# A change to a kernel

A Trainium2 kernel in Tile for eight cores. Each change is traced through the code before it is run; then its result is given, and at the end why.

## The inputs

From the reference program:

~~~python
D_MODEL = 1024
BATCH = 1
SEQ = 1024
DEPTH = 1
DEC_BATCH = 1
DEC_SEQ = 512
PAST_LEN = 128
HEAD_DIM = 128
N_Q_HEADS = 8
N_KV_HEADS = 2
GROUP = N_Q_HEADS // N_KV_HEADS
Q_WIDTH = N_Q_HEADS * HEAD_DIM
KV_WIDTH = N_KV_HEADS * HEAD_DIM
WINDOW = 128
BLOCK = 128
ROT_DIM = HEAD_DIM // 4
ROPE_THETA = 500000.0
NEG_BIG = -1e30
LRU_WIDTH = 1280
LRU_BLOCKS = 10
LRU_BLOCK_DIM = LRU_WIDTH // LRU_BLOCKS
CONV_WIDTH = 4
CONV_PAD_LEFT = 2
LRU_C = 8.0
N_DIRS = 2
D_FF = ((8 * D_MODEL // 3 + 255) // 256) * 256
EPS = 1e-6
IN_WIDTH = Q_WIDTH + 2 * KV_WIDTH + 2 * LRU_WIDTH + 2 * D_MODEL
kernel_name = "hybrid_swa_rglru_parallel_encoder"
_drawn_inputs = setup_float32
def setup_float32(seed: int = 0) -> dict:
    key = jax.random.key(0)
    ks = jax.random.split(key, 24)
    f32 = jnp.float32
    def nrm(k, shape, fan_in):
        return jax.random.normal(k, shape, f32) * (fan_in ** -0.5)
    def gain(k):
        return 1.0 + 0.05 * jax.random.normal(k, (DEPTH, D_MODEL), f32)
    a0 = jax.random.uniform(ks[12], (DEPTH, N_DIRS, LRU_WIDTH), f32, 0.9, 0.999)
    sig = a0 ** (1.0 / LRU_C)
    lam = jnp.log(sig) - jnp.log1p(-sig)
    return {
        "x_prompt": jax.random.normal(ks[0], (BATCH, SEQ, D_MODEL), f32),
        "x_sample": jax.random.normal(ks[1], (DEC_BATCH, DEC_SEQ, D_MODEL), f32),
        "norm_mix_pre": gain(ks[2]),
        "w_in": nrm(ks[3], (DEPTH, D_MODEL, IN_WIDTH), D_MODEL),
        "attn_sink": 0.5 * jax.random.normal(ks[4], (DEPTH, N_Q_HEADS), f32),
        "conv_w": nrm(ks[5], (DEPTH, CONV_WIDTH, LRU_WIDTH), CONV_WIDTH),
        "conv_b": 0.02 * jax.random.normal(ks[6], (DEPTH, LRU_WIDTH), f32),
        "lru_w_a": nrm(ks[7], (DEPTH, N_DIRS, LRU_BLOCKS, LRU_BLOCK_DIM, LRU_BLOCK_DIM), LRU_BLOCK_DIM),
        "lru_b_a": 0.02 * jax.random.normal(ks[8], (DEPTH, N_DIRS, LRU_WIDTH), f32),
        "lru_w_i": nrm(ks[9], (DEPTH, N_DIRS, LRU_BLOCKS, LRU_BLOCK_DIM, LRU_BLOCK_DIM), LRU_BLOCK_DIM),
        "lru_b_i": 0.02 * jax.random.normal(ks[10], (DEPTH, N_DIRS, LRU_WIDTH), f32),
        "lru_lambda": lam,
        "w_attn_proj": nrm(ks[13], (DEPTH, Q_WIDTH, D_MODEL), Q_WIDTH),
        "w_rec_proj": nrm(ks[14], (DEPTH, LRU_WIDTH, D_MODEL), LRU_WIDTH),
        "w_out": nrm(ks[15], (DEPTH, D_MODEL, D_MODEL), D_MODEL),
        "norm_mix_post": gain(ks[16]),
        "norm_ffn_pre": gain(ks[17]),
        "w_ffn_in": nrm(ks[18], (DEPTH, D_MODEL, 2 * D_FF), D_MODEL),
        "w_ffn_out": nrm(ks[19], (DEPTH, D_FF, D_MODEL), D_FF),
        "norm_ffn_post": gain(ks[20]),
    }
def setup_float32(seed=0):
    import zlib
    import numpy as np
    out = dict(_drawn_inputs(seed))
    spreads = {}
    factors = {'attn_sink': 8.0, 'lru_b_a': 8.0, 'lru_b_i': 8.0}
    for name, (base, spread) in spreads.items():
        noise = np.random.default_rng([zlib.crc32(name.encode()), seed]).standard_normal(out[name].shape)
        drawn = base * np.exp(spread * noise) if base else spread * noise
        out[name] = __import__('jax').numpy.asarray(drawn.astype(out[name].dtype))
    for name, factor in factors.items():
        out[name] = (out[name] * factor).astype(out[name].dtype)
    return out
def setup_inputs():
    return {k: jnp.asarray(v).astype(jnp.bfloat16) for k, v in setup_float32(0).items()}
~~~

## The kernel

This version passes the check below. Parts that the changes do not touch are left out, as marked.

~~~python
import numpy as np
import ml_dtypes
import concourse.bass as bass
import concourse.tile as tile
from concourse import mybir
from concourse.kernels.custom_comms.operand import DstId, remote_transfer
from concourse.libnrt import (
    PhysicalAddress,
    TRN2_NUM_CORES_PER_NODE,
    get_dma_mask_from_physical,
    logical_to_physical_core_id,
)
BF = mybir.dt.bfloat16
# ... lines 14 to 16 left out
AX = mybir.AxisListType
# ... lines 18 to 20 left out
NP, NS = 128, 64
NT = NP + NS
NC_ = NT + 6
NX = NC_ - 3
HD = 128
NQ, NKV = 8, 2
LB = 10
# ... lines 28 to 37 left out
def _tables():
# ... lines 39 to 43 left out
    tab = np.zeros((8, 128, 1), np.float32)
    for c in range(8):
        pos = np.concatenate([c * NP + np.arange(NP), c * NS + np.arange(NS)])
# ... lines 47 to 49 left out
        q = c * NP + np.arange(NP)[:, None]
        k = (c - 1) * NP + np.arange(384)[None, :]
# ... lines 52 to 55 left out
        tab[c] = 1
        if c == 0:
            tab[c, 1:3, 0] = 0
            tab[c, 68:70, 0] = 0
        if c == 7:
            tab[c, 0, 0] = 0
            tab[c, 67, 0] = 0
# ... lines 63 to 66 left out
    ident = np.eye(128, dtype=np.float32)
    cst = np.concatenate([ident, rot, np.ones((128, 128), np.float32)], axis=1).astype(bf)
# ... lines 69 to 71 left out
    return trig, msk.astype(bf), tab, cst, fold
def kernel(tc, ins, outs):
    from contextlib import ExitStack
    with ExitStack() as ctx:
        ctx.enter_context(tc.manual_schedule())
        _kernel(ctx, tc, ins, outs)
def _kernel(ctx, tc, ins, outs):
    nc = tc.nc
    V, A, G, T, S = nc.vector, nc.scalar, nc.gpsimd, nc.tensor, nc.sync
# ... lines 81 to 86 left out
    pc = ctx.enter_context(tc.sbuf_pool(name="persist", bufs=1))
# ... lines 88 to 90 left out
    pa = pa_cm.__enter__()
    def bank(name, dt=F32):
        return ps.tile([128, 512] if dt is F32 else [128, 1024], dt, name=name, tag="bank")
    def keep_warm(b, n):
        for _ in range(n):
            T.matmul(b[:, 0:128], wz[:], wz[:], start=True, stop=True)
    def wtile(name):
        return pw.tile([128, 5120], BF, name=name, tag="w")
    wz = pc.tile([128, 128], BF, name="wz")
    V.memset(wz[:], 0.0)
    pid_s = S.partition_id()
    pid_v = V.partition_id()
    pid_g = G.partition_id()
    pid_t = T.partition_id()
    xp = ins["x_prompt"][0]
# ... lines 106 to 113 stand in the diff
    prm2 = pa.tile([32, 128], BF, name="prm2")
    tab = pa.tile([128, 1], F32, name="tab")
    trig = pa.tile([32, 2, NT], F32, name="trig")
    msk = pa.tile([128, 704], BF, name="msk")
    sink = pa.tile([128, 12], BF, name="sink")
    ident, rot, ones = cst[:, 0:128], cst[:, 128:256], cst[:, 256:384]
    mskp, msks = msk[:, 0:384], msk[:, 384:704]
    wt0 = wtile("wrx0")
    wt1 = wtile("wrx1")
    wrx = [t[:].rearrange("p (k c) -> p k c", k=8) for t in (wt0, wt1)]
# ... lines 124 to 134 stand in the diff
    A.preload_act_table_set("natural_log_exp_and_others")
    def prow(dst, r0, ap, n):
# ... lines 137 to 149 stand in the diff
    def late_loads():
        G.dma_start(out=msk[:], in_=t_msk[bass.ds(pid_g, 1), :, :].rearrange("o p f -> (o p) f"))
        sk = ins["attn_sink"]
        G.dma_start(out=sink[:, 0:8], in_=sk[0].partition_broadcast(128))
        for h in range(2):
            G.dma_start(
                out=sink[64 * h : 64 * h + 64, 8:12],
                in_=sk[0].rearrange("(g h) -> h g", h=2)[h].partition_broadcast(64),
            )
    prow(prm2, 0, ins["norm_mix_post"][0].rearrange("(b p) -> b p", p=128), 8)
    prow(prm2, 8, ins["norm_ffn_pre"][0].rearrange("(b p) -> b p", p=128), 8)
    def stream(name, src, n, c0, w):
# ... lines 162 to 164 left out
        for k in range(0, n, step):
            e = min(n, k + step)
            S.dma_start(out=v[:, k:e, :], in_=src[:, k:e, c0 : c0 + w])
        return v
    wlru_t = wtile("wlru")
    wlru = wlru_t[:].rearrange("p (g n c) -> p g n c", g=2, n=20)
    lsrc = [ins["lru_w_a"][0].rearrange("d n c e -> c (d n) e"), ins["lru_w_i"][0].rearrange("d n c e -> c (d n) e")]
    for i in range(2):
        for d in range(2):
            S.dma_start(out=wlru[:, i, 10 * d : 10 * d + 10], in_=lsrc[i][:, 10 * d : 10 * d + 10])
# ... lines 175 to 177 left out
    eps1 = pc.tile([128, 3], F32, name="eps1")
# ... lines 179 to 181 left out
    ssx = pa.tile([128, 2], F32, name="ssx")
    V.memset(ssx[:], 1.0)
    every = pa.tile([128, 12, KVF], BF, name="every")
    own = every[:, bass.ds(pid_v + 2, 1), :].rearrange("p o c -> p (o c)")
    V.memset(every[:, 0:2], 0.0)
    V.memset(every[:, 10:12], 0.0)
    V.memset(own[64:128, 384:640], 0.0)
    carry = [pa.tile([128, 2, LB, 2], F32, name=f"carry{d}") for d in range(2)]
# ... lines 190 to 192 left out
    def arms(engines):
        node = TRN2_NUM_CORES_PER_NODE
        for arm in tc.SwitchCoreId(engines, n=4 * node):
# ... lines 196 to 201 left out
            yield rank, to
    def neighbours():
        near, far = every[:, 2:10, :], every[:, 2:10, 256:640]
        for rank, to in arms([mybir.EngineType.Pool]):
            for o in (-1, 1, -2, 2):
                p = (rank + o) % 8
                part = near if abs(o) == 1 else far
                ids, mask = to(p)
                cc1.remote_dma_fused(
                    [
                        remote_transfer(
                            dst_ids=ids,
                            dma_engine_mask=mask,
                            remote_sem=cc1.sems[0].sem,
                            src=part[:, rank, :],
                            dst=part[:, rank, :],
                        )
                    ]
                )
        cc1.wait_inc(cc1.sems[0], 8 * 4, acquire=[every[:]])
    def gather(i, out, src):
        inc = cc1.remote_dma_broadcast_einops(out, src, remote_sem=cc1.sems[i], repeat="R p f -> S p R f")
        cc1.wait_inc(cc1.sems[i], inc, acquire=[out])
# ... lines 225 to 271 stand in the diff
        for k in ks:
            for b in range(5):
                T.matmul(
                    banks[b // 2][:, (b % 2) * NC_ : (b % 2 + 1) * NC_],
                    wrx[g][:, k, 128 * b : 128 * b + 128],
                    hT[:, k, :],
                    start=(k == 0 and b % 2 == 0),
                    stop=(k == 7 and (b % 2 == 1 or b == 4)),
                    skip_group_check=True,
                )
    def xr_evac(g, banks):
        for i in range(3):
# ... lines 284 to 294 stand in the diff
        for j in range(n):
            b = 5 * g + 2 * i + j
            for t in range(4):
                T.matmul(
                    pb[:, j * NX : (j + 1) * NX], diag[:, b, t, :], xr[:, b, t : t + NX], start=t == 0, stop=t == 3
                )
        for j in range(n):
            b = 5 * g + 2 * i + j
            V.tensor_scalar(
                out=xc[:, b, :],
                in0=pb[:, j * NX : (j + 1) * NX],
                scalar1=par[:, 40 + b : 41 + b],
# ... lines 307 to 343 stand in the diff
    def proj2(w, c0, rhs, n, nk=KT):
        b = bank("proj")
        for j in range(2):
            for k in range(nk):
                T.matmul(
                    b[:, j * n : (j + 1) * n],
                    w[:, k, c0 + 128 * j : c0 + 128 * j + 128],
# ... lines 351 to 355 left out
    def proj_steps(w, c0, rhs, n, done, nk=KT):
        b = bank("proj")
        for j in range(2):
            for k in range(nk):
                T.matmul(
                    b[:, j * n : (j + 1) * n],
                    w[:, k, c0 + 128 * j : c0 + 128 * j + 128],
# ... lines 363 to 366 left out
                if k % 4 == 3:
                    yield
        done(b[:, 0 : 2 * n].rearrange("p (j c) -> p j c", j=2))
    def rope_mm(dst):
        r = bank("rot")
        T.matmul(r[:, 0 : 2 * NT], rot, dst, start=True, stop=True)
        return r[0:32, 0 : 2 * NT].rearrange("p (j c) -> p j c", j=2)
    def rope_ew(dst, rv, E=None):
        E = E or G
        t1 = pa.tile([32, 2, NT], F32, name="rope1", bufs=1)
        t2 = pa.tile([32, 2, NT], F32, name="rope2", bufs=3)
        E.tensor_tensor(out=t1[:], in0=dst[0:32], in1=trig[:, 0, :].unsqueeze(1).to_broadcast([32, 2, NT]), op=ALU.mult)
        V.tensor_tensor(out=t2[:], in0=rv, in1=trig[:, 1, :].unsqueeze(1).to_broadcast([32, 2, NT]), op=ALU.mult)
        E.tensor_tensor(out=dst[0:32], in0=t1[:], in1=t2[:], op=ALU.add)
    kT = pa.tile([128, 2, NT], BF, name="kT")
    qT = pa.tile([128, NQ, NT], BF, name="qT", tag="xr")
# ... lines 383 to 403 stand in the diff
    first, last = (FI, LA), (LA, FI)
    fl = lambda t: t[:].rearrange("p b c -> p (b c)")
    rev = lambda d, ap: ap if d == 0 else ap[:, ::-1]
    lg, av = tr, asq
    def loga(d, g):
        (V if g and d else G).tensor_tensor(
            out=lg[d][:, 5 * g : 5 * g + 5, :],
            in0=tr[d][:, 5 * g : 5 * g + 5, :],
            in1=c8[:, 10 * d + 5 * g : 10 * d + 5 * g + 5].unsqueeze(2).to_broadcast([128, 5, NX]),
            op=ALU.mult,
# ... lines 414 to 422 stand in the diff
        else:
            G.tensor_tensor(out=tr[d][:], in0=av[d][:], in1=av[d][:], op=ALU.mult)
    def q_rope(i):
        dst = qT[:, 2 * i : 2 * i + 2, :]
        rope_ew(dst, rope_mm(dst))
        G.tensor_copy(out=qTs[:, 2 * i : 2 * i + 2, :], in_=qT[:, 2 * i : 2 * i + 2, NP:NT])
    wrg = [stream(f"wrg{i}", wk, 8, O_RG + 640 * i, 640) for i in range(2)]
    gl = pa.tile([128, LB, NT], BF, name="gl", tag="hT")
    rgb = {}
    def rg(i):
        b = bank("rg")
        for j in range(2):
            n = 2 * i + j
            for k in range(KT):
                T.matmul(
                    b[:, j * NT : (j + 1) * NT],
                    wrg[n // 5][:, k, 128 * (n % 5) : 128 * (n % 5) + 128],
                    hTm[:, k, :],
                    start=k == 0,
                    stop=k == 7,
                )
# ... lines 444 to 453 stand in the diff
    nmx = pa.tile([128, 12], F32, name="nmx")
    den = pa.tile([128, 12], F32, name="den")
    esk = pa.tile([128, 12], F32, name="esk")
    sms = [pa.tile([128, 384], F32, name=f"sm{i}", tag="sm", bufs=5) for i in range(12)]
    pm = [pa.tile([128, 384], BF, name=f"p{i}") for i in range(12)]
    wlen = lambda i: 384 if i < 8 else 320
    kw = every[:, bass.ds(pid_t + 1, 3), :]
    kws = every[:, bass.ds(pid_t, 5), :]
    sbank = {}
    def scores(i):
        n = wlen(i)
        b = sbank[i] = bank("sc")
        if i < 8:
            kvh = i // 4
            T.matmul(b[:, 0:384], qT[:, i, 0:NP], kw[:, :, 128 * kvh : 128 * kvh + 128], start=True, stop=True)
        else:
            g = i - 8
            kvh = g // 2
            T.matmul(
                b[:, 0:320],
                qTs[:, 2 * g : 2 * g + 2, :].rearrange("p h c -> p (h c)"),
                kws[:, :, 256 + 64 * kvh : 256 + 64 * kvh + 64],
                start=True,
                stop=True,
            )
    def rowmax(lo, hi):
        for i in range(lo, hi):
            n = wlen(i)
            V.tensor_tensor_reduce(
                out=sms[i][:, 0:n],
                in0=sbank[i][:, 0:n],
                in1=(mskp if i < 8 else msks),
                op0=ALU.add,
                op1=ALU.max,
                scale=scale,
                scalar=sinkf[:, i : i + 1],
                accum_out=mx[:, i : i + 1],
            )
        c = slice(lo, hi)
        V.tensor_scalar(out=nmx[:, c], in0=mx[:, c], scalar1=-1.0, scalar2=None, op0=ALU.mult)
        V.tensor_tensor(out=esk[:, c], in0=sinkf[:, c], in1=mx[:, c], op=ALU.subtract)
    def exps(lo, hi):
        c = slice(lo, hi)
        for i in range(lo, hi):
            n = wlen(i)
# ... lines 499 to 514 stand in the diff
    cH = [pa.tile([128, 20, 9], F32, name=f"cH{d}") for d in range(2)]
    cA = [pa.tile([128, 20, 9], F32, name=f"cA{d}") for d in range(2)]
    f3 = lambda t: t[:].rearrange("p s r -> p (s r)")
    for d in range(2):
        G.memset(cH[d][:, :, 0:1], 0.0)
        G.memset(cA[d][:, :, 0:1], 0.0)
    sg = [pc.tile([128, KT, NT], BF, name=nm) for nm in ("ga", "gr")]
# ... lines 522 to 524 left out
    def gates(m, i, j):
        if j == 0:
            wgate(m, i)
        z = proj2(wg[m, i], 256 * j, hTm, NT)
        A.activation(sg[m][:, 4 * i + 2 * j : 4 * i + 2 * j + 2, :], z, AF.Tanh, scale=0.5)
    def sqroot(d):
        A.activation(beta[d][:], tr[d][:], AF.Sqrt, bias=eps1[:, 2:3], scale=-(1.0 - 2.0**-22))
    def gated(d):
        V.tensor_tensor(out=ix[d][:], in0=ti[d][:], in1=xc[:], op=ALU.mult)
    def carry_exp(d):
        A.activation(carry[d][:, 0], carry[d][:, 0], AF.Exp)
    def drive(d):
        V.tensor_copy(out=a0[d][:], in_=first[d](av[d]))
        V.memset(first[d](av[d]), 0.0)
    def drive_mul(d):
        (V, G)[d].tensor_tensor(out=ix[d][:], in0=ix[d][:], in1=beta[d][:], op=ALU.mult)
    def local(d):
        V.tensor_tensor_scan(
            out=rev(d, fl(h0[d])), data0=rev(d, fl(av[d])), data1=rev(d, fl(ix[d])), initial=0.0, op0=ALU.mult, op1=ALU.add
        )
        V.tensor_copy(out=carry[d][:, 1], in_=last[d](h0[d]))
    def send(d):
        gather(1 + d, cev[d][:], carry[d][:].rearrange("p a b s -> p (a b s)"))
    def final(d):
# ... lines 549 to 551 left out
        V.tensor_copy(out=cA[d][:, :, 1:9], in_=ev[:, 0])
        V.tensor_copy(out=cH[d][:, :, 1:9], in_=ev[:, 1])
        V.tensor_tensor_scan(out=f3(cH[d]), data0=f3(cA[d]), data1=f3(cH[d]), initial=0.0, op0=ALU.mult, op1=ALU.add)
        off = pid_v if d == 0 else (pid_v * 7 + 7) % 8
        hv = cH[d][:, :, bass.ds(off, 1)].rearrange("p (b s) o -> p b (s o)", s=2)
        V.tensor_tensor(out=a0[d][:], in0=a0[d][:], in1=hv, op=ALU.mult)
        V.tensor_tensor(out=first[d](ix[d]), in0=first[d](ix[d]), in1=a0[d][:], op=ALU.add)
    rec = pc.tile([128, LB, NT], BF, name="rec")
    def final_scan(d, g=None):
        sl = slice(0, LB) if g is None else slice(5 * g, 5 * g + 5)
        f = lambda t: t[:, sl, :].rearrange("p b c -> p (b c)")
        V.tensor_tensor_scan(
            out=rev(d, f(hl[d])), data0=rev(d, f(av[d])), data1=rev(d, f(ix[d])), initial=0.0, op0=ALU.mult, op1=ALU.add
        )
    def rec_out(g):
        sl = slice(5 * g, 5 * g + 5)
        for (lo, n), s0 in zip(((0, NP), (NP, NS)), (0, 131)):
            V.tensor_tensor(
                out=rec[:, sl, lo : lo + n], in0=hl[0][:, sl, s0 : s0 + n], in1=hl[1][:, sl, s0 : s0 + n], op=ALU.add
            )
        V.tensor_tensor(out=rec[:, sl], in0=rec[:, sl], in1=gl[:, sl], op=ALU.mult)
    attnT = pc.tile([128, NQ, NT], BF, name="attnT")
    pts = {}
    def tr_prompt(g):
        pp = pm[4 * g : 4 * g + 4]
        pT = pts[g] = pa.tile([128, 3, 4, 128], BF, name="pT", tag=("xc", "pT")[g])
        for kb in range(3):
            tb = bank("tp")
            for h in range(4):
                T.matmul(
                    tb[:, 128 * h : 128 * h + 128],
                    pp[h][:, 128 * kb : 128 * kb + 128],
                    dg[4 * g + h][:],
                    start=True,
                    stop=True,
                )
            A.activation(pT[:, kb], tb[:].rearrange("p (h c) -> p h c", h=4), AF.Copy)
    def pv_prompt(g):
        pT = pts[g]
        o = bank("pv")
        for kb in range(3):
            vw = every[:, bass.ds(pid_t + (1 + kb), 1), 640 + 128 * g : 768 + 128 * g].rearrange("p o c -> p (o c)")
            T.matmul(o[:], vw, pT[:, kb], start=kb == 0, stop=kb == 2)
        A.activation(attnT[:, 4 * g : 4 * g + 4, 0:NP], o[:].rearrange("p (h c) -> p h c", h=4), AF.Copy)
    def tr_sample(g):
        pp = pm[8 + 2 * g : 10 + 2 * g]
        pTs = pts[2 + g] = pa.tile([64, 5, 2, 128], BF, name="pTs", tag=("pTs", "pT")[g])
        for k0, kn in ((0, 2), (2, 2), (4, 1)):
            tb = bank("ts")
            v = tb[0:64, 0 : 256 * kn].rearrange("p (k h c) -> p k h c", k=kn, h=2)
            for kb in range(kn):
                for h in range(2):
                    T.matmul(
                        v[:, kb, h],
                        pp[h][:, 64 * (k0 + kb) : 64 * (k0 + kb) + 64],
                        dg[8 + 2 * g + h][:],
# ... lines 608 to 614 stand in the diff
        for kb in range(5):
            vw = every[0:64, bass.ds(pid_t + kb, 1), 384 + 128 * g : 512 + 128 * g].rearrange("p o c -> p (o c)")
            T.matmul(o[:, 0:256], vw, pTs[:, kb], start=kb == 0, stop=kb == 4)
# ... lines 618 to 648 stand in the diff
            if k % 4 == 3:
                yield
        V.tensor_copy(out=own[0:64, 384:640], in_=vs[0:64, 0:256])
        neighbours()
    def q_steps(i):
        def done(z):
            V.tensor_copy(out=qT[:, 2 * i : 2 * i + 2, :], in_=z)
        yield from proj_steps(wqs[i // 2], 256 * (i % 2), hTm, NT, done)
    def qs(lo, hi):
        for i in range(lo, hi):
# ... lines 659 to 763 stand in the diff
    final_scan(1, 0)
    rec_out(0)
    cc1_cm.__exit__(None, None, None)
    pa_cm.__exit__(None, None, None)
    pf = ctx.enter_context(tc.sbuf_pool(name="phase_c", bufs=1, reuse_waits="tile"))
    rows = lambda ap: ap.rearrange("(k p) c -> p k c", p=128)
    mg = pf.tile([128, KT, NT], BF, name="mg")
    for i in range(2):
        w = stream(f"wap{i}", rows(ins["w_attn_proj"][0]), 8, 512 * i, 512)
        for j in range(2):
            z = proj2(w, 256 * j, attnT, NT)
            sl = slice(4 * i + 2 * j, 4 * i + 2 * j + 2)
            V.scalar_tensor_tensor(out=mg[:, sl], in0=sg[0][:, sl], scalar=1.0, in1=z, op0=ALU.add, op1=ALU.mult)
    wrp = [stream(f"wrp{i}", rows(ins["w_rec_proj"][0]), 10, 512 * i, 512) for i in range(2)]
    rpb = [bank(f"rp{j}") for j in range(4)]
    for gi, g in enumerate((1, 0)):
        for j in range(4):
            for jj in range(2):
                for k in range(5 * g, 5 * g + 5):
                    c0 = 256 * (j % 2) + 128 * jj
                    T.matmul(
                        rpb[j][:, jj * NT : (jj + 1) * NT],
                        wrp[j // 2][:, k, c0 : c0 + 128],
# ... lines 787 to 791 left out
    for j in range(4):
# ... lines 793 to 795 left out
        V.scalar_tensor_tensor(out=mt[:], in0=sg[1][:, sl], scalar=1.0, in1=z, op0=ALU.add, op1=ALU.mult)
        V.tensor_tensor(out=mg[:, sl], in0=mg[:, sl], in1=mt[:], op=ALU.add)
    A.preload_act_table_set("natural_log_exp_and_others")
    def rstd_of(name, sums, n, eps_col, scale=1.0 / D):
        lg = pc.tile([128, n], F32, name=name + "_ln", tag="rs_ln")
        r = pc.tile([128, n], F32, name=name)
        A.activation(lg[:], sums, AF.Ln, bias=eps1[:, eps_col : eps_col + 1], scale=scale)
        A.activation(r[:], lg[:], AF.Exp, scale=-0.5)
# ... lines 804 to 810 left out
    for k in range(KT):
        G.tensor_scalar(out=xTw[:, k], in0=xT[:, k], scalar1=par2[:, 8 + k : 9 + k], scalar2=None, op0=ALU.mult)
    SC, PC = slice(NP, NT), slice(0, NP)
    width = {id(SC): NS, id(PC): NP}
    wo = [stream(f"wo{i}", rows(ins["w_out"][0]), 8, 512 * i, 512) for i in range(2)]
    def colsum(t, c):
        n = width[id(c)]
        b = bank("cs")
        for k in range(8):
            T.matmul(b[:, 0:n], ones, t[:, k, c], start=k == 0, stop=k == 7)
        return b[:, 0:n]
    def wo_evac(z, m, c):
        nm = m.stop - m.start
        A.activation(sq1[:, m, c], z, AF.Square)
        V.tensor_tensor(
            out=yT[:, m, c], in0=z, in1=par2[:, m].unsqueeze(2).to_broadcast([128, nm, width[id(c)]]), op=ALU.mult
        )
    def x1_mul(c, r1, lo, hi):
        V.tensor_tensor(
            out=yT[:, lo:hi, c],
            in0=yT[:, lo:hi, c],
            in1=r1[:].unsqueeze(1).to_broadcast([128, hi - lo, width[id(c)]]),
            op=ALU.mult,
        )
    def x1_add(c, lo, hi):
        for b in range(lo, hi):
            V.scalar_tensor_tensor(
# ... lines 838 to 841 left out
                op0=ALU.mult,
                op1=ALU.add,
            )
        G.tensor_tensor(out=x1[:, lo:hi, c], in0=yT[:, lo:hi, c], in1=xT[:, lo:hi, c], op=ALU.add)
    def x1_sq(c, lo, hi):
        A.activation(sq2[:, lo:hi, c], x1[:, lo:hi, c], AF.Square)
    bs = bank("wos")
    for k in range(8):
        for m in range(8):
            T.matmul(
                bs[:, m * NS : (m + 1) * NS],
# ... lines 853 to 858 left out
    bsv = bs[:].rearrange("p (m c) -> p m c", m=8)
    for h in range(2):
        wo_evac(bsv[:, 4 * h : 4 * h + 4], slice(4 * h, 4 * h + 4), SC)
    def wo_prompt(i):
        b = bank("wop")
        for mm in range(2):
            m = 2 * i + mm
            for k in range(8):
                T.matmul(
# ... lines 868 to 915 left out
        V.tensor_tensor(out=g[:], in0=zg, in1=rb, op=ALU.mult)
        A.activation(g[:], g[:], AF.Silu)
        V.tensor_tensor(out=u[:], in0=zu, in1=rb, op=ALU.mult)
        V.tensor_tensor(out=fT[:, 2 * j : 2 * j + 2, c], in0=u[:], in1=g[:], op=ALU.mult)
# ... lines 920 to 960 left out
    cc = ctx.enter_context(tc.collective(replica_groups=GROUPS, shared_outs=[e[:] for e in evs], sems=4))
# ... lines 962 to 971 left out
        G.dma_start(out=fold[n][:], in_=t_fold[0 if n == 64 else 1])
    wfo = []
    k0 = 0
# ... lines 975 to 979 left out
    for gi, (kind, t0, n) in enumerate(groups):
        nh = 128 // n
        w = D // nh
        kn = 8 // nh
# ... lines 984 to 992 left out
        V.tensor_copy(out=x1t[gi][:], in_=tsb[:, 0:w])
# ... lines 994 to 1016 left out
        V.tensor_tensor(out=yw[:], in0=yb[:, 0:w], in1=nfs[n][:], op=ALU.mult)
        return ss, yw
    def finish_b(gi, ss, yw):
# ... lines 1020 to 1025 left out
        rs = rstd_of(f"rsf{gi}", fs[:, 0:1], 1, 0)
        V.scalar_tensor_tensor(out=ot, in0=yw[:], scalar=rs[:, 0:1], in1=x1t[gi][:], op0=ALU.mult, op1=ALU.add)
# ... lines 1028 to 1063 left out
~~~

## The check

Each version is built for the chip and then run in the instruction-level simulator with its race detector on. The run must end, and the outputs must be finite and agree with the reference within bounds. A version can fail by a data race, a semaphore race, a deadlock, NaN or inf, wrong values, a read of memory that it has not written, or a refusal by the build. The simulator fills memory that was never written with NaN and refuses most reads of bytes that still belong to an earlier tile. Tile gives a tile its slot at its first write; tiles of one tag take their slots in the order in which the code first writes them, while other ready work may be reordered; a deadlock over slots is found when the kernel is built.

## Change 1, to the kernel above

~~~diff
--- before.py
+++ after.py
@@ -106,8 +106,11 @@
     xs = ins["x_sample"][0]
     wk = ins["w_in"][0].rearrange("(k p) c -> p k c", p=128)
     x4 = pa.tile([128, 4, D], BF, name="x4", tag="x4")
-    xa, xna = x4[:, 0], x4[:, 2]
-    xb, xnb = x4[0:70, 1], x4[0:70, 3]
+    xa, xsq = x4[:, 0], x4[:, 2]
+    xb, xsqb = x4[0:70, 1], x4[0:70, 3]
+    prmw = pa.tile([40, 128], BF, name="prmw")
+    ones32 = pa.tile([128, 128], F32, name="ones32")
+    G.memset(ones32[:], 1.0)
     cst = pc.tile([128, 384], BF, name="cst")
     prm0 = pa.tile([8, 128], BF, name="prm0")
     prm = pa.tile([128, 128], BF, name="prm")
@@ -124,11 +127,12 @@
     def rx_load(g, k, e):
         S.dma_start(out=wrx[g][:, k:e, :], in_=wk[:, k:e, O_RX + 640 * g : O_RX + 640 * g + 640])
     A.dma_start(out=cst[:], in_=t_cst[:, :])
+    A.dma_start(out=prm0[:], in_=ins["norm_mix_pre"][0].rearrange("(b p) -> b p", p=128))
     pid_a = A.partition_id()
     S.dma_start(out=xa, in_=xp[bass.ds(pid_s * NP, NP), :])
     S.dma_start(out=xb[3:67, :], in_=xs[bass.ds(pid_s * NS, NS), :])
+    S.dma_start(out=xb[1:3, :], in_=xs[bass.ds((pid_s * 64 + 510) % 512, 2), :])
     A.dma_start(out=xb[68:70, :], in_=xp[bass.ds((pid_a * 128 + 1022) % 1024, 2), :])
-    A.dma_start(out=xb[1:3, :], in_=xs[bass.ds((pid_a * 64 + 510) % 512, 2), :])
     G.dma_start(out=xb[0:1, :], in_=xp[bass.ds((pid_g * 128 + 128) % 1024, 1), :])
     G.dma_start(out=xb[67:68, :], in_=xs[bass.ds((pid_g * 64 + 64) % 512, 1), :])
     G.dma_start(out=tab[:], in_=t_tab[bass.ds(pid_g, 1), :, :].rearrange("o p f -> (o p) f"))
@@ -137,13 +141,12 @@
         S.dma_start(out=dst[r0 : r0 + n, :], in_=ap)
     for k in range(0, 8, 2):
         rx_load(0, k, k + 2)
-        if k == 0:
-            S.dma_start(out=prm0[:], in_=ins["norm_mix_pre"][0].rearrange("(b p) -> b p", p=128))
-    prow(prm, 0, ins["conv_w"][0].rearrange("t (b p) -> (t b) p", p=128), 40)
-    prow(prm, 40, ins["conv_b"][0].rearrange("(b p) -> b p", p=128), 10)
-    prow(prm, 50, ins["lru_b_a"][0].rearrange("d (b p) -> (d b) p", p=128), 20)
-    prow(prm, 70, ins["lru_b_i"][0].rearrange("d (b p) -> (d b) p", p=128), 20)
-    prow(prm, 90, ins["lru_lambda"][0].rearrange("d (b p) -> (d b) p", p=128), 20)
+        if k == 2:
+            prow(prmw, 0, ins["conv_w"][0].rearrange("t (b p) -> (t b) p", p=128), 40)
+    prow(prm, 0, ins["conv_b"][0].rearrange("(b p) -> b p", p=128), 10)
+    prow(prm, 10, ins["lru_b_a"][0].rearrange("d (b p) -> (d b) p", p=128), 20)
+    prow(prm, 30, ins["lru_b_i"][0].rearrange("d (b p) -> (d b) p", p=128), 20)
+    prow(prm, 50, ins["lru_lambda"][0].rearrange("d (b p) -> (d b) p", p=128), 20)
     for k in range(0, 8, 2):
         rx_load(1, k, k + 2)
     G.dma_start(out=trig[:], in_=t_trig[bass.ds(pid_g, 1), :, :, :].rearrange("o p a f -> (o p) a f"))
@@ -225,47 +228,58 @@
     xT = pc.tile([128, KT, NT], BF, name="xT")
     hT = pa.tile([128, KT, NC_], BF, name="hT", tag="hT")
     hTm = pa.tile([128, KT, NT], BF, name="hTm")
-    par0 = pc.tile([128, 8], F32, name="par0")
+    par0 = pa.tile([128, 8], F32, name="par0")
+    par = pc.tile([128, 128], F32, name="par")
+    rs = pa.tile([128, NC_], F32, name="rs")
+    dx = pa.tile([128, NC_], F32, name="dx")
     wb = bank("warm")
-    keep_warm(wb, 28)
+    keep_warm(wb, 24)
     rA = bank("rA", BF)
     rB = bank("rB", BF)
     rb0 = [bank(f"rxa{i}") for i in range(3)]
-    pt0 = rB[:, 1000:1008]
+    pp0 = bank("pp0", BF)
+    pt0, ptw = pp0[:, 0:8], pp0[:, 64:104]
     rAv = rA[:].rearrange("p (k c) -> p k c", k=8)
     rBv = rB[:, 0 : 8 * 70].rearrange("p (k c) -> p k c", k=8)
+    T.transpose(pt0, prm0[:], ident[0:8, 0:8])
+    V.tensor_copy(out=par0[:], in_=pt0)
+    A.activation(xsq, xa, AF.Square, accum_out=ssx[:, 0:1])
+    A.activation(xsqb, xb, AF.Square, accum_out=ssx[0:70, 1:2])
+    def hT_evac(v, c0, n, k0, k1):
+        V.tensor_tensor(
+            out=hT[:, k0:k1, c0 : c0 + n],
+            in0=v[:, k0:k1, :],
+            in1=par0[:, k0:k1].unsqueeze(2).to_broadcast([128, k1 - k0, n]),
+            op=ALU.mult,
+        )
     for k in range(8):
         T.transpose(rAv[:, k, :], xa[:, 128 * k : 128 * k + 128], ident)
+    hT_evac(rAv, 0, 128, 0, 2)
     for k in range(8):
         T.transpose(rBv[:, k, :], xb[:, 128 * k : 128 * k + 128], ident[0:70, 0:70])
-    T.transpose(pt0, prm0[:], ident[0:8, 0:8])
-    keep_warm(wb, 12)
-    V.scalar_tensor_tensor(
-        out=xna, in0=xa, scalar=1.0, in1=xa, op0=ALU.mult, op1=ALU.mult, accum_out=ssx[:, 0:1]
-    )
-    A.activation(xnb, xb, AF.Square, accum_out=ssx[0:70, 1:2])
+    keep_warm(wb, 5)
+    hT_evac(rBv, 128, 70, 0, 2)
+    for k0, k1 in ((2, 5), (5, 8)):
+        hT_evac(rAv, 0, 128, k0, k1)
+        hT_evac(rBv, 128, 70, k0, k1)
     lnx = pa.tile([128, 2], F32, name="lnx")
     rx = pa.tile([128, 2], F32, name="rx")
     A.activation(lnx[:], ssx[:], AF.Ln, bias=eps1[:, 0:1], scale=1.0 / D)
     A.activation(rx[:], lnx[:], AF.Exp, scale=-0.5)
-    V.tensor_scalar(out=xna, in0=xa, scalar1=rx[:, 0:1], scalar2=None, op0=ALU.mult)
+    V.tensor_scalar(out=dx[:, 0:128], in0=ident, scalar1=rx[:, 0:1], scalar2=None, op0=ALU.mult)
     V.tensor_scalar(
-        out=xnb, in0=xb, scalar1=rx[0:70, 1:2], scalar2=tab[0:70, 0:1], op0=ALU.mult, op1=ALU.mult
+        out=dx[0:70, 128:198],
+        in0=ident[0:70, 0:70],
+        scalar1=rx[0:70, 1:2],
+        scalar2=tab[0:70, 0:1],
+        op0=ALU.mult,
+        op1=ALU.mult,
     )
-    V.tensor_copy(out=par0[:], in_=pt0)
-    hb = [bank(f"xt{g}", BF)[:, 0:594].rearrange("p (k c) -> p k c", k=3) for g in range(3)]
-    for k in range(8):
-        T.transpose(hb[k // 3][:, k % 3, 0:128], xna[:, 128 * k : 128 * k + 128], ident)
-    for k in range(8):
-        T.transpose(hb[k // 3][:, k % 3, 128:198], xnb[:, 128 * k : 128 * k + 128], ident[0:70, 0:70])
-    for k in range(8):
-        v = hb[k // 3][:, k % 3, :]
-        if k in (3, 4, 5):
-            A.activation(hT[:, k, :], v, AF.Copy, scale=par0[:, k : k + 1])
-        else:
-            V.tensor_scalar(out=hT[:, k, :], in0=v, scalar1=par0[:, k : k + 1], scalar2=None, op0=ALU.mult)
-    A.activation(xT[:, :, 0:128], rAv, AF.Copy)
-    A.activation(xT[:, :, 128:192], rBv[:, :, 3:67], AF.Copy)
+    def row_scale():
+        b = bank("rs")
+        T.matmul(b[:, 0:128], ones32[:], dx[:, 0:128], start=True, stop=True)
+        T.matmul(b[:, 128:198], ones32[0:70, :], dx[0:70, 128:198], start=True, stop=True)
+        A.activation(rs[:], b[:, 0:198], AF.Copy)
     xr = pa.tile([128, LB, XW], BF, name="xr", tag="xr")
     xc = pa.tile([128, LB, NX], BF, name="xc", tag="xc")
     def recx(g, banks, ks):
@@ -284,11 +298,17 @@
             n = 2 if i < 2 else 1
             b = 5 * g + 2 * i
             z = banks[i][:, 0 : n * NC_].rearrange("p (b c) -> p b c", b=n)
-            if g == 0:
-                A.activation(xr[:, b : b + n, 2:200], z, AF.Copy)
-            else:
-                V.tensor_copy(out=xr[:, b : b + n, 2:200], in_=z)
-        V.tensor_copy(out=xr[:, 5 * g : 5 * g + 5, 0:2], in_=xr[:, 5 * g : 5 * g + 5, 198:200])
+            V.tensor_tensor(
+                out=xr[:, b : b + n, 2:200], in0=z, in1=rs[:].unsqueeze(1).to_broadcast([128, n, NC_]), op=ALU.mult
+            )
+            V.tensor_copy(out=xr[:, b : b + n, 0:2], in_=xr[:, b : b + n, 198:200])
+    def hTm_part(E, c0, h, n, k0=0, k1=8):
+        E.tensor_tensor(
+            out=hTm[:, k0:k1, c0 : c0 + n],
+            in0=hT[:, k0:k1, h : h + n],
+            in1=rs[:, h : h + n].unsqueeze(1).to_broadcast([128, k1 - k0, n]),
+            op=ALU.mult,
+        )
     def conv(g, i):
         n = 2 if i < 2 else 1
         pb = bank("cv")
@@ -307,37 +327,42 @@
                 scalar2=None,
                 op0=ALU.add,
             )
-    recx(0, rb0, range(0, 4))
-    V.tensor_copy(out=hTm[:, :, 0:128], in_=hT[:, :, 0:128])
-    V.tensor_copy(out=hTm[:, :, 128:192], in_=hT[:, :, 131:195])
-    par = pc.tile([128, 128], F32, name="par")
+    diag = pa.tile([128, LB, 4, 128], BF, name="diag", tag="diag")
+    recx(0, rb0, range(0, 2))
+    T.transpose(ptw, prmw[:], ident[0:40, 0:40])
+    V.tensor_copy(out=par[:, 0:40], in_=ptw)
+    recx(0, rb0, range(2, 4))
+    row_scale()
+    A.activation(xT[:, :, 0:128], rAv, AF.Copy)
+    A.activation(xT[:, :, 128:192], rBv[:, :, 3:67], AF.Copy)
+    recx(0, rb0, range(4, 7))
     par2 = pc.tile([128, 16], F32, name="par2")
     pt = bank("pt", BF)
-    T.transpose(pt[:, 0:110], prm[0:110, :], ident[0:110, 0:110])
-    V.tensor_copy(out=par[:, 0:110], in_=pt[:, 0:110])
     cw = lambda t, b: par[:, 10 * t + b : 10 * t + b + 1]
-    diag = pa.tile([128, LB, 4, 128], BF, name="diag", tag="diag")
     lam = par[:, 90:110]
     c8 = pa.tile([128, 20], F32, name="c8")
     ab = pa.tile([128, 20], F32, name="ab")
+    def diags(E, b0, b1):
+        for b in range(b0, b1):
+            for t in range(4):
+                E.tensor_scalar(out=diag[:, b, t, :], in0=ident, scalar1=cw(t, b), scalar2=None, op0=ALU.mult)
+    diags(G, 3, 5)
+    diags(V, 0, 3)
+    diags(G, 8, 10)
+    hTm_part(G, 128, 131, 64)
+    late_loads()
+    T.transpose(pt[:, 0:70], prm[0:70, :], ident[0:70, 0:70])
+    recx(0, rb0, range(7, 8))
+    V.tensor_copy(out=par[:, 40:110], in_=pt[:, 0:70])
+    xr_evac(0, rb0)
     V.tensor_scalar(out=ab[:], in0=lam, scalar1=-1.0, scalar2=None, op0=ALU.mult)
     V.tensor_tensor(out=ab[:], in0=ab[:], in1=lam, op=ALU.max)
     V.tensor_scalar(out=c8[:], in0=lam, scalar1=-1.0, scalar2=0.0, op0=ALU.mult, op1=ALU.max)
     A.activation(ab[:], ab[:], AF.Exp, scale=-1.0)
     A.activation(ab[:], ab[:], AF.Ln, bias=1.0)
-    def diags(E, b0, b1):
-        for b in range(b0, b1):
-            for t in range(4):
-                E.tensor_scalar(out=diag[:, b, t, :], in0=ident, scalar1=cw(t, b), scalar2=None, op0=ALU.mult)
-    diags(V, 0, 4)
-    diags(G, 4, 5)
-    diags(G, 7, 10)
-    late_loads()
     V.tensor_tensor(out=c8[:], in0=c8[:], in1=ab[:], op=ALU.add)
     V.tensor_scalar(out=c8[:], in0=c8[:], scalar1=-8.0, scalar2=None, op0=ALU.mult)
     A.preload_act_table_set("sigmoid_and_others")
-    recx(0, rb0, range(4, 8))
-    xr_evac(0, rb0)
     diags(V, 5, 7)
     rb1 = [bank(f"rxb{i}") for i in range(3)]
     recx(1, rb1, range(0, 4))
@@ -383,21 +408,21 @@
     qTs = pa.tile([128, NQ, NS], BF, name="qTs")
     tr = [pa.tile([128, LB, NX], F32, name=f"tr{d}") for d in range(2)]
     ti = [pa.tile([128, LB, NX], BF, name=f"ti{d}") for d in range(2)]
-    def gate(i, b):
+    def gate(i, d, b):
         g = bank("gate")
-        for d in range(2):
-            n = 10 * d + b
-            T.matmul(g[:, d * NX : (d + 1) * NX], wlru[:, i, n, :], xc[:, b, :], start=True, stop=True)
-        for d in range(2):
-            n = 10 * d + b
+        bs = range(b, b + 2 if b < 9 and b != 4 else b + 1)
+        for j, c in enumerate(bs):
+            T.matmul(g[:, j * NX : (j + 1) * NX], wlru[:, i, 10 * d + c, :], xc[:, c, :], start=True, stop=True)
+        for j, c in enumerate(bs):
+            n = 10 * d + c
             A.activation(
-                (tr, ti)[i][d][:, b, :],
-                g[:, d * NX : (d + 1) * NX],
+                (tr, ti)[i][d][:, c, :],
+                g[:, j * NX : (j + 1) * NX],
                 AF.Sigmoid,
                 bias=par[:, 50 + 20 * i + n : 51 + 20 * i + n],
             )
     asq = [pa.tile([128, LB, NX], F32, name=f"asq{d}", tag=("x4", "diag")[d]) for d in range(2)]
-    beta = [pa.tile([128, LB, NX], BF, name=f"beta{d}") for d in range(2)]
+    beta = []
     a0 = [pa.tile([128, LB, 2], F32, name=f"a0{d}") for d in range(2)]
     FI = lambda ap: ap[:, :, 0:132:131]
     LA = lambda ap: ap[:, :, 127:195:67]
@@ -414,9 +439,15 @@
         )
     def decay(d):
         A.activation(av[d][:], lg[d][:], AF.Exp)
+    lsum = [pa.tile([128, LB, 96], F32, name=f"lsum{d}", tag=f"beta{d}") for d in range(2)]
+    def logsum_half(d):
+        for c0, c1, n in ((0, 0, 64), (64, 131, 32)):
+            G.tensor_tensor(
+                out=lsum[d][:, :, c0 : c0 + n], in0=lg[d][:, :, c1 : c1 + n], in1=lg[d][:, :, c1 + n : c1 + 2 * n], op=ALU.add
+            )
     def logsum_v(d):
-        V.reduce_sum(out=carry[d][:, 0, :, 0:1], in_=lg[d][:, :, 0:128], axis=AX.X)
-        V.reduce_sum(out=carry[d][:, 0, :, 1:2], in_=lg[d][:, :, 131:195], axis=AX.X)
+        V.reduce_sum(out=carry[d][:, 0, :, 0:1], in_=lsum[d][:, :, 0:64], axis=AX.X)
+        V.reduce_sum(out=carry[d][:, 0, :, 1:2], in_=lsum[d][:, :, 64:96], axis=AX.X)
     def square(d):
         if d == 0:
             A.activation(tr[d][:], av[d][:], AF.Square)
@@ -444,10 +475,7 @@
         rgb[i] = b
     def rg_evac(i):
         z = rgb[i][:, 0 : 2 * NT].rearrange("p (j c) -> p j c", j=2)
-        if i < 3:
-            V.tensor_copy(out=gl[:, 2 * i : 2 * i + 2, :], in_=z)
-        else:
-            A.activation(gl[:, 2 * i : 2 * i + 2, :], z, AF.Copy)
+        A.activation(gl[:, 2 * i : 2 * i + 2, :], z, AF.Copy)
     scale = 1.0 / float(np.sqrt(HD))
     sinkf = pa.tile([128, 12], F32, name="sinkf")
     mx = pa.tile([128, 12], F32, name="mx")
@@ -499,16 +527,12 @@
             A.activation(pm[i][:, 0:n], sms[i][:, 0:n], AF.Exp, bias=nmx[:, i : i + 1], accum_out=den[:, i : i + 1])
         A.activation(esk[:, c], esk[:, c], AF.Exp)
     dg = {}
-    def normp(lo, hi, E):
+    def normp(lo, hi):
         c = slice(lo, hi)
-        V.tensor_tensor(out=den[:, c], in0=den[:, c], in1=esk[:, c], op=ALU.add)
-        V.reciprocal(out=den[:, c], in_=den[:, c])
+        G.tensor_tensor(out=den[:, c], in0=den[:, c], in1=esk[:, c], op=ALU.add)
         for i in range(lo, hi):
             dg[i] = pa.tile([128, 128], BF, name=f"dg{i}", tag="dg", bufs=8)
-            if E is A:
-                A.activation(dg[i][:], ident, AF.Copy, scale=den[:, i : i + 1])
-            else:
-                E.tensor_scalar(out=dg[i][:], in0=ident, scalar1=den[:, i : i + 1], scalar2=None, op0=ALU.mult)
+            G.tensor_scalar(out=dg[i][:], in0=ident, scalar1=den[:, i : i + 1], scalar2=None, op0=ALU.divide)
     h0 = tr
     ix = ti
     hl = beta
@@ -608,7 +632,10 @@
                         start=True,
                         stop=True,
                     )
-            A.activation(pTs[:, k0 : k0 + kn], v, AF.Copy)
+            if k0 == 2:
+                V.tensor_copy(out=pTs[:, k0 : k0 + kn], in_=v)
+            else:
+                A.activation(pTs[:, k0 : k0 + kn], v, AF.Copy)
     def pv_sample(g):
         pTs = pts[2 + g]
         o = bank("pvs")
@@ -618,31 +645,38 @@
         A.activation(attnT[:, 4 * g : 4 * g + 4, NP:NT], o[:, 0:256].rearrange("p (h c) -> p h c", h=4), AF.Copy)
     for i in range(3):
         conv(0, i)
+    hTm_part(V, 0, 0, 128, 0, 4)
+    diags(V, 7, 8)
     pt2 = bank("pt2", BF)
     T.transpose(pt2[:, 0:16], prm2[0:16, :], ident[0:16, 0:16])
     V.tensor_copy(out=par2[:], in_=pt2[:, 0:16])
-    recx(1, rb1, range(4, 5))
     for k in range(3):
-        gate(0, k)
-        recx(1, rb1, range(5 + k, 6 + k))
+        recx(1, rb1, range(4 + k, 5 + k))
+        gate(0, 0, 2 * k)
+    recx(1, rb1, range(7, 8))
     xr_evac(1, rb1)
-    gate(0, 3)
-    gate(0, 4)
+    for b in (0, 2, 4):
+        gate(0, 1, b)
+    conv(1, 0)
+    hTm_part(V, 0, 0, 128, 4, 8)
+    conv(1, 1)
+    gate(0, 0, 5)
+    conv(1, 2)
+    gate(0, 1, 5)
     def k_done(z):
         V.tensor_copy(out=kT[:], in_=z)
     def kv_steps():
         yield from proj_steps(wkv, 0, hTm, NT, k_done)
-        yield
-        krot = rope_mm(kT[:])
-        rope_ew(kT[:], krot, V)
-        V.tensor_copy(out=own[:, 0:256].rearrange("p (j c) -> p j c", j=2), in_=kT[:, :, 0:NP])
-        V.tensor_copy(out=own[:, 256:384].rearrange("p (j c) -> p j c", j=2), in_=kT[:, :, NP:NT])
         vp = bank("vp")
         for k in range(KT):
             T.matmul(vp[:, 0:256], hTm[:, k, 0:NP], wkv[:, k, 256:512], start=k == 0, stop=k == 7)
             if k % 4 == 3:
                 yield
+        krot = rope_mm(kT[:])
+        rope_ew(kT[:], krot, V)
         V.tensor_copy(out=own[:, 640:896], in_=vp[:, 0:256])
+        V.tensor_copy(out=own[:, 0:256].rearrange("p (j c) -> p j c", j=2), in_=kT[:, :, 0:NP])
+        V.tensor_copy(out=own[:, 256:384].rearrange("p (j c) -> p j c", j=2), in_=kT[:, :, NP:NT])
         vs = bank("vs")
         for k in range(KT):
             T.matmul(vs[0:64, 0:256], hTm[:, k, NP:NT], wkv[:, k, 256:512], start=k == 0, stop=k == 7)
@@ -659,105 +693,100 @@
             yield from q_steps(i)
             if i:
                 q_rope(i - 1)
+            if i == 2:
+                square(1)
+                logsum_v(1)
     kvs, qg = kv_steps(), qs(0, 4)
-    next(kvs, None)
-    next(kvs, None)
-    conv(1, 0)
-    conv(1, 1)
-    gate(0, 5)
-    conv(1, 2)
-    gate(0, 6)
-    next(kvs, None)
-    gate(0, 7)
-    next(kvs, None)
+    units = [(0, 0, 7), (0, 1, 7), (0, 0, 9), (0, 1, 9)] + [(1, d, b) for d in range(2) for b in (0, 2, 4, 5, 7, 9)]
     loga(0, 0)
     loga(1, 0)
-    gate(0, 8)
-    gate(0, 9)
-    next(kvs, None)
-    gate(1, 0)
-    next(kvs, None)
-    gate(1, 1)
-    for _ in kvs:
+    def steps():
+        yield from kvs
+        yield from qg
+    st = steps()
+    it = iter(units)
+    for n, u in enumerate(it):
+        next(st, None)
+        gate(*u)
+        if n == 4:
+            loga(0, 1)
+            logsum_half(0)
+        if n in (8, 9):
+            gate(*next(it))
+        if n == 9:
+            logsum_v(0)
+            loga(1, 1)
+            logsum_half(1)
+    A.preload_act_table_set("exp_and_others")
+    decay(0)
+    decay(1)
+    for _ in st:
         pass
-    loga(1, 1)
-    loga(0, 1)
-    for b in range(2, 10):
-        gate(1, b)
-        next(qg, None)
-        if b == 6:
-            logsum_v(1)
-    A.preload_act_table_set("exp_and_others")
-    next(qg, None)
-    next(qg, None)
-    logsum_v(0)
-    decay(1)
-    decay(0)
-    for _ in range(6):
-        next(qg, None)
-    gated(0)
-    square(1)
-    for _ in qg:
-        pass
-    gated(1)
-    V.tensor_copy(out=sinkf[:], in_=sink[:])
-    for i in range(4):
-        scores(i)
     carry_exp(0)
     carry_exp(1)
     square(0)
-    rowmax(0, 4)
+    gated(0)
+    scores(0)
+    scores(1)
+    rg(0)
+    q_rope(3)
+    gated(1)
+    V.tensor_copy(out=sinkf[:], in_=sink[:])
+    scores(2)
+    scores(3)
     A.preload_act_table_set("sqrt_and_others")
+    beta += [pa.tile([128, LB, NX], BF, name=f"beta{d}", tag=f"beta{d}") for d in range(2)]
     sqroot(0)
+    drive(0)
+    drive_mul(0)
+    for i in range(0, 2):
+        if i:
+            rg(i)
+        rg_evac(i)
     sqroot(1)
     A.preload_act_table_set("exp_and_others")
-    for i in range(3):
+    local(0)
+    send(0)
+    drive_mul(1)
+    for i in range(2, 5):
         rg(i)
         rg_evac(i)
-    q_rope(3)
-    drive_mul(1)
-    drive(0)
-    drive_mul(0)
-    for i in range(3, 5):
-        rg(i)
-        rg_evac(i)
-    exps(0, 4)
-    local(0)
-    send(0)
+    rowmax(0, 4)
+    gates(0, 0, 0)
+    gates(0, 0, 1)
     for i in range(4, 8):
         scores(i)
+    exps(0, 4)
+    normp(0, 4)
     rowmax(4, 8)
-    gates(0, 0, 0)
-    gates(0, 0, 1)
-    normp(0, 4, G)
     gates(0, 1, 0)
-    gates(0, 1, 1)
-    exps(4, 8)
     for i in range(8, 12):
         scores(i)
     rowmax(8, 12)
-    normp(4, 8, G)
+    exps(4, 8)
+    normp(4, 8)
     drive(1)
     local(1)
     send(1)
+    gates(0, 1, 1)
     gates(1, 0, 0)
-    gates(1, 0, 1)
+    exps(8, 12)
+    normp(8, 12)
     tr_prompt(0)
-    exps(8, 12)
-    gates(1, 1, 0)
-    pv_prompt(0)
-    tr_prompt(1)
-    normp(8, 12, V)
     final(0)
     final_scan(0)
+    gates(1, 0, 1)
+    pv_prompt(0)
+    gates(1, 1, 0)
+    A.preload_act_table_set("gelu_apprx_tanh_and_others")
+    A.activation(gl[:], gl[:], AF.Gelu_apprx_tanh)
+    tr_prompt(1)
     gates(1, 1, 1)
     pv_prompt(1)
     tr_sample(0)
     tr_sample(1)
     pv_sample(0)
     pv_sample(1)
-    A.preload_act_table_set("gelu_apprx_tanh_and_others")
-    A.activation(gl[:], gl[:], AF.Gelu_apprx_tanh)
     final(1)
     final_scan(1, 1)
     rec_out(1)
~~~

### Trace

1. Hunk list.
 - H1: `xna/xnb` become scratch `xsq/xsqb`; new `prmw` [40,128], `ones32` F32.
 - H2: `prm0` loads on A, `xb[1:3]` on S.
 - H3: conv_w goes to `prmw`; `prm` rows shift to 0, 10, 30, 50.
 - H4: `hT` is evacuated with the gain but without the token factor from banks rA and rB; `dx`, `rs`, `pp0`, `row_scale`.
 - H5: `xr_evac` multiplies by `rs`; `hTm_part`.
 - H6: reordered recx, diags, `par`.
 - H7: `gate(i,d,b)` pairs two blocks; `beta=[]`.
 - H8: `lsum` on tags beta0/beta1.
 - H9: `rg_evac` on A; `normp` on G with divide.
 - H10: `tr_sample` partly on V.
 - H11: new main order over tags bank, sm, dg, beta, xc.

2. Are all rows of `xb` still written? Row 0 comes from G, 1:3 from S, 3:67 from S, 67 from G, 68:70 from A. That is 70 rows. `xsq` is only written.

3. Parameter columns. `prmw` (40 rows) is transposed into `pp0[:,64:104]` and copied to `par[:,0:40]`; `cw` reads `10*t+b`, at most 39. `prm[0:70]` goes to `par[:,40:110]`: conv_b 40..49, b_a 50..69, b_i 70..89, lambda 90..109. `par[:,40+b]`, `50+20*i+n` and `lam` agree. The first diags come after `V.tensor_copy(out=par[:, 0:40], in_=ptw)`.

4. The algebra. Before, hT held x times rx times tab times gain. Now hT holds x times gain, and the token factor must be applied elsewhere: after the recx matmuls, or to hT before the matmuls that read hTm. `dx[:,0:128]` is diag(rx[:,0]); `dx[0:70,128:198]` is diag(rx·tab). Ones times a diagonal gives the factor of column c on all 128 partitions. The second matmul uses K=70, so the unwritten rows 70..127 of those columns are not read. Its `start=True` clears bits, not data, of columns 0:128, by the Trainium skill's PSUM page, and that group is complete. `xr_evac` multiplies z [128,n,198] by rs; `hTm_part` uses h=0 (128) and h=131 (64). Those are all users of hT in the printed lines, so the scale is applied once.

5. Operands. `hT_evac` has one PSUM input and `par0` in SBUF; xr_evac likewise. G's new operations (`hTm_part`, lsum, normp) touch SBUF only. For `op0=ALU.divide` on G the Trainium skill does not say whether it is allowed; den = den + esk is positive, so the value equals the former reciprocal product. This stays a small refusal risk.

6. PSUM slots at the start, in first-write order: wb, pp0, rA, rB, rb0 ×3, rs, which is eight. `pt` is ninth and takes wb, whose last access `keep_warm(wb, 5)` was issued earlier on T. The pool's line is left out; eight banks is the physical count. pp0 holds two finished transposes; no accumulation is open there. recx pieces 0-2, 2-4, 4-7, 7-8 cover k=0..7, with start only at k=0. rb1 comes after `xr_evac(0, rb0)`.

7. diags: G 3-5, V 0-3, G 8-10, V 5-7, V 7-8. All ten blocks exist. conv(1,1) reads 7 and 8, after `diags(V, 7, 8)`.

8. gate pairs. b=0→0,1; 2→2,3; 4→4; 5→5,6; 7→7,8; 9→9. Two columns make 390 fp32, inside 512. For i=0, blocks 0..6 of both directions are emitted before the loop; units add 7..9. i=1 covers six starts for both d.

9. The unit loop. There are 16 units, and n=8 and n=9 each take an extra one, so 14 trips. n=0..3 complete tr; n=4 runs `loga(0, 1)` and `logsum_half(0)` after `loga(0, 0)`. n=9 runs logsum_v(0), loga(1,1), logsum_half(1). n=13 is (1,1,9). kv yields 4+2+2=8 times; nexts 9..12 are q0, 13 and 14 the first half of q1. So i==2 with `square(1)` and `logsum_v(1)` is reached only in `for _ in st`, after `decay(1)`. Could square(1) overwrite lg[1] too early? decay(1) and logsum_half(1) have read it by then.

10. lsum: columns 0:64 hold 0:64 plus 64:128; columns 64:96 hold 131:163 plus 163:195. The sums are complete. lsum is 3840 bytes per partition, beta 3900, sharing a tag. `beta += [...]` extends the list in place, so `hl = beta` sees the tiles. Beta's first write, sqroot(d), follows logsum_v(d).

11. Recurrence order: square(0) before drive(0) zeroes av; sqroot before local overwrites tr; gated before drive_mul; drive_mul(1) before local(1); carry_exp before send. xc's last reads, gated, precede pT on tag xc. gl (tag hT) is first written after the last hT read. No early read appears.

12. Tag sm, bufs=5. Now `rowmax(8, 12)` precedes `exps(4, 8)`. sms0..4 take five slots; exps(0,4) frees four; sms5..8 take those; sms9 needs sms4's slot, freed by A's exp i=4, written later in the code. Is that a cycle? V holds at sms9. A's exp 4 needs sms4 and nmx[:,4], both from the earlier rowmax(4,8), and the table, preloaded earlier on A. A's prior work is gates(0,1,0), fed by T alone. T needs scores banks freed by rowmax(0,4). Nothing A needs lies behind sms9, so A advances and V follows, provided other engines' ready work may pass the blocked write, as the check states.

13. Tag dg, bufs=8. `normp(8, 12)` now precedes `tr_prompt(0)`. dg8..11 need the slots of dg0..3, read only by tr_prompt(0) on T. Those matmuls need dg0..3, pm0..3 and banks freed by A or by V's rowmax; nothing from G behind dg8. Four slots are freed and four needed. send(1) precedes on G and depends on V's local(1), which follows rowmax(8,12) and so A's exps. The chain has no loop.

14. Banks in mid-phase: sc0, sc1, rg0, rot, sc2, sc3, rg1, rg2 make eight; rg3 takes rot (freed by V's t2), rg4 takes rg0 (freed by A). rowmax(0,4) frees the score banks after local(0), which waits on A's sqroot(0) and not on T. No loop.

15. Scores: heads 0 and 1 are roped by q_rope(0), 2 and 3 by q_rope(1), 4..7 after q_rope(3) is issued. Tanh in gates(1,1,1) follows the gelu preload; the skill says a compiler pass puts a load before every activation that needs one.

16. Space: prmw, ones32, rs and dx add about 2.4 KiB. The total cannot be formed.

17. Weighing. No wrong index, early read or uncovered block was found. The riskiest new access is sms9's write before its slot's reader is written in the code; it is closed by `bias=nmx[:, i : i + 1]` for i=4, which needs only rowmax(4,8). dg8 is next, closed by tr_prompt(0) needing only dg0..3. If the builder's slot handling or a coarser dependency on nmx turned either into a cycle, the build would report a deadlock; that is the main alternative. The forecast is a pass.

Verdict before the run: it passes the check (chance of passing: 72 in 100).

### Result

The version was refused by the build.

~~~text
AssertionError: tensor_scalar on nc.gpsimd: op0=divide and op1=bypass must each be one of bypass, add, subtract, mult, max, min, is_equal, is_gt, is_ge, is_le, is_lt, the Pool engine's TENSOR_SCALAR op set (neuron-cc: NCC_IXCG966 "Instruction engine check failed (Pool)"; a bit-vector op pair is a Vector-engine-only form there, NCC_IBIR766). not_equal and the bit-vector ops run on nc.vector.tensor_scalar; divide, pow, mod and abs_max on neither engine's tensor_scalar
~~~

## Trying a fix

Step 5 named this operation and left it as a small refusal risk. The message settles it: `normp` calls `G.tensor_scalar` with `op0=ALU.divide`, and divide is outside the Pool engine's TENSOR_SCALAR set; it is on neither engine's `tensor_scalar`. One repair is `V.reciprocal` on `den`, then `ALU.mult` on G.

~~~diff
--- before.py
+++ after.py
@@ -531,7 +531,8 @@
         c = slice(lo, hi)
         G.tensor_tensor(out=den[:, c], in0=den[:, c], in1=esk[:, c], op=ALU.add)
+        V.reciprocal(out=den[:, c], in_=den[:, c])
         for i in range(lo, hi):
             dg[i] = pa.tile([128, 128], BF, name=f"dg{i}", tag="dg", bufs=8)
-            G.tensor_scalar(out=dg[i][:], in0=ident, scalar1=den[:, i : i + 1], scalar2=None, op0=ALU.divide)
+            G.tensor_scalar(out=dg[i][:], in0=ident, scalar1=den[:, i : i + 1], scalar2=None, op0=ALU.mult)
     h0 = tr
     ix = ti
~~~

Both forms stood in the version that passed: `V.reciprocal` on `den` and a G `tensor_scalar` with `ALU.mult`. The reciprocal adds a wait of V on G. For `normp(4, 8)`, G waits on A's exps, which need only the earlier `rowmax(4, 8)`; for `normp(8, 12)`, G's dg8 waits for `tr_prompt(0)`, after the reciprocal. No cycle shows. The refusal may have hidden a slot deadlock or a space overflow, since the build stopped early. Chance of passing: 74 in 100.

The patched version passed the check.

The run confirms that `op0=ALU.divide` was the only obstacle; the patched version was not run on a chip. The patch cures the fault for the check. It gives up part of the move of `normp` to G: three reciprocals return to V, each between G's addition and G's multiplications, so V's later work, `final(0)` for one, queues behind them. The printed code shows no other divide to mend.

## Why change 1 failed

The deciding rule comes from the message: each op of a Pool `tensor_scalar` must belong to a short set, and divide is not in it. The assertion concerns the instruction as written, so values, order and slots play no part and the positivity of `den` cannot help. Before the change, `V.reciprocal` inverted `den`, and the per-head lines that followed used only `ALU.mult` or an activation's `scale`.

On a chip. The build refuses this version, so no program exists and nothing reaches a chip.

The trace in hindsight. Step 5 went wrong. It reached `op0=ALU.divide`, left its legality open, and then argued that the value equals the former reciprocal product. That answers a question about numbers, while the open one was legality. The step left it as "a small refusal risk", and step 17 made a slot deadlock the main alternative instead.

The diff gave a warning. The removed code had `V.reciprocal` followed by `op0=ALU.mult`, and the other printed `tensor_scalar` lines on G or `E`, such as those in `diags` and `xTw`, use mult. Divide appears nowhere else in the printed code, so no passing line vouched for it.

Steps 12 and 13 named slot risks and closed them; the refused build tested neither. The patched version keeps `rowmax(8, 12)` before `exps(4, 8)` and `normp(8, 12)` before `tr_prompt(0)`, and it passed, so both orders are accepted there. The counts in steps 8 and 9 hold on recount. Step 16 is slightly high: the four tiles take 256 + 512 + 792 + 792 = 2352 bytes per partition, about 2.3 KiB, which does not bear on the refusal.

To carry over. When a change gives a Pool or Vector `tensor_scalar` an ALU op that no passing line uses there, treat its legality as an open refusal and weigh it as such. By this message divide is refused on both, so an equal value from reciprocal and mult is no evidence.
